# A change to a kernel

A Trainium2 kernel in Tile for eight cores. Each change is traced through the code before it is run; then its result is given, and at the end why.

## The inputs

From the reference program:

~~~python
D_MODEL = 1024
BATCH = 1
SEQ = 1024
DEPTH = 1
N_MIXERS = 2
EXPAND = 2
D_INNER = EXPAND * D_MODEL
SSD_HEAD_DIM = 64
SSD_HEADS = D_INNER // SSD_HEAD_DIM
SSD_GROUPS = 8
SSD_STATE = 128
SSD_CONV = 5
SSD_CHUNK = 128
CONV_DIM = D_INNER + 2 * SSD_GROUPS * SSD_STATE
SSD_IN = D_INNER + CONV_DIM + 2 * SSD_HEADS
POOL_WINDOWS = (2, 4, 8, 16)
POOL_GROUPS = len(POOL_WINDOWS)
POOL_GROUP_DIM = D_INNER // POOL_GROUPS
POOL_IN = 2 * D_INNER
EPS = 1e-6
DT_MIN = 1e-3
DT_MAX = 1e-1
kernel_name = "bidir_ssd_pool_hybrid"
_drawn_inputs = setup_float32
def setup_float32(seed: int = 0) -> dict:
    key = jax.random.key(0)
    ks = jax.random.split(key, 20)
    n_ssd = len(range(0, DEPTH, N_MIXERS))
    n_pool = DEPTH - n_ssd
    f32 = jnp.float32
    x = jax.random.normal(ks[0], (BATCH, SEQ, D_MODEL), f32)
    norm_w = 1.0 + 0.02 * jax.random.normal(ks[1], (DEPTH, D_MODEL), f32)
    ssd_w_in = jax.random.normal(ks[2], (n_ssd, D_MODEL, SSD_IN), f32) * D_MODEL ** -0.5
    ssd_conv_w = jax.random.normal(ks[3], (n_ssd, SSD_CONV, CONV_DIM), f32) * SSD_CONV ** -0.5
    ssd_conv_b = 0.02 * jax.random.normal(ks[4], (n_ssd, CONV_DIM), f32)
    dt0 = jnp.exp(jax.random.uniform(ks[5], (n_ssd, 2, SSD_HEADS), f32,
                                     math.log(DT_MIN), math.log(DT_MAX)))
    ssd_dt_bias = dt0 + jnp.log(-jnp.expm1(-dt0))
    ssd_a_log = jnp.log(jax.random.uniform(ks[6], (n_ssd, 2, SSD_HEADS), f32, 1.0, 16.0))
    ssd_d = 1.0 + 0.1 * jax.random.normal(ks[7], (n_ssd, SSD_HEADS), f32)
    ssd_norm_w = 1.0 + 0.02 * jax.random.normal(ks[8], (n_ssd, D_INNER), f32)
    ssd_w_out = jax.random.normal(ks[9], (n_ssd, D_INNER, D_MODEL), f32) * D_INNER ** -0.5
    pool_w_in = jax.random.normal(ks[10], (n_pool, D_MODEL, POOL_IN), f32) * D_MODEL ** -0.5
    pool_mix_w = jax.random.normal(ks[11], (n_pool, POOL_GROUPS, POOL_GROUP_DIM, POOL_GROUP_DIM),
                                   f32) * POOL_GROUP_DIM ** -0.5
    pool_scale = 1.0 + 0.1 * jax.random.normal(ks[12], (n_pool, D_INNER), f32)
    pool_w_out = jax.random.normal(ks[13], (n_pool, D_INNER, D_MODEL), f32) * D_INNER ** -0.5
    final_norm_w = 1.0 + 0.02 * jax.random.normal(ks[14], (D_MODEL,), f32)
    return {"x": x, "norm_w": norm_w,
            "ssd_w_in": ssd_w_in, "ssd_conv_w": ssd_conv_w, "ssd_conv_b": ssd_conv_b,
            "ssd_dt_bias": ssd_dt_bias, "ssd_a_log": ssd_a_log, "ssd_d": ssd_d,
            "ssd_norm_w": ssd_norm_w, "ssd_w_out": ssd_w_out,
            "pool_w_in": pool_w_in, "pool_mix_w": pool_mix_w, "pool_scale": pool_scale,
            "pool_w_out": pool_w_out, "final_norm_w": final_norm_w}
def setup_float32(seed=0):
    import zlib
    import numpy as np
    out = dict(_drawn_inputs(seed))
    spreads = {}
    factors = {}
    for name, (base, spread) in spreads.items():
        noise = np.random.default_rng([zlib.crc32(name.encode()), seed]).standard_normal(out[name].shape)
        drawn = base * np.exp(spread * noise) if base else spread * noise
        out[name] = __import__('jax').numpy.asarray(drawn.astype(out[name].dtype))
    for name, factor in factors.items():
        out[name] = (out[name] * factor).astype(out[name].dtype)
    return out
def setup_inputs():
    return {k: jnp.asarray(v).astype(jnp.bfloat16) for k, v in setup_float32(0).items()}
~~~

## The kernel

This version passes the check below.

~~~python
from concourse import mybir
import concourse.bass as bass
ALL = ("core_a", "core_b", "hbm")
BF = mybir.dt.bfloat16
F32 = mybir.dt.float32
AF = mybir.ActivationFunctionType
OP = mybir.AluOpType
EPS = 1e-6
GROUPS = [list(range(8))]
def input_shard_spec():
    return {
        "ssd_w_out": (None, None, ALL),
        "ssd_d": (None, ALL),
        "ssd_dt_bias": (None, None, ALL),
        "ssd_a_log": (None, None, ALL),
    }
def kernel(tc, ins, outs):
    nc = tc.nc
    V, G, S, T, SP = nc.vector, nc.gpsimd, nc.scalar, nc.tensor, nc.sync
    x, win, wout = ins["x"], ins["ssd_w_in"], ins["ssd_w_out"]
    convw, convb = ins["ssd_conv_w"], ins["ssd_conv_b"]
    out = outs[0]
    LNEXP = "natural_log_exp_and_others"
    order = [3, 4, 2, 5, 1, 6, 0, 7]
    forder = [0, 7, 1, 6, 2, 5, 3, 4]
    ck = lambda c: slice(128 * c, 128 * c + 128)
    with (
        tc.sbuf_pool(name="const", bufs=1) as cp,
        tc.sbuf_pool(name="big", bufs=1) as bp,
        tc.sbuf_pool(name="work", bufs=3) as wp,
        tc.sbuf_pool(name="rep", bufs=3) as rp,
        tc.sbuf_pool(name="row", bufs=2) as qp,
        tc.psum_pool(name="psA", bufs=5) as pA,
        tc.psum_pool(name="psC", bufs=3) as pC,
        tc.manual_schedule(),
    ):
        ident = cp.tile([128, 128], BF, name="ident")
        masks = cp.tile([128, 2, 128], BF, name="masks")
        smask = cp.tile([128, 2, 128], BF, name="smask")
        ones = cp.tile([128, 128], BF, name="ones")
        epst = cp.tile([128, 1], F32, name="epst")
        nrm = cp.tile([8, 128], BF, name="nrm")
        snrm = cp.tile([16, 128], BF, name="snrm")
        prm = cp.tile([6, 4, 128], BF, name="prm")
        dtb = cp.tile([128, 8], BF, name="dtb")
        alog = cp.tile([128, 8], BF, name="alog")
        drow = cp.tile([128, 4], BF, name="drow")
        xT = bp.tile([128, 8, 1024], BF, name="xT", tag="xT")
        xTn = bp.tile([128, 8, 1024], BF, name="xTn", tag="xTn")
        Wbc = bp.tile([128, 8, 2, 128], BF, name="Wbc", tag="Wbc")
        Wx = bp.tile([128, 8, 256], BF, name="Wx", tag="Wx")
        Wz = bp.tile([128, 8, 256], BF, name="Wz", tag="Wz")
        Wdt64 = bp.tile([128, 8, 2, 32], BF, name="Wdt64")
        Wdt = bp.tile([128, 8, 2, 4], BF, name="Wdt")
        xres = bp.tile([128, 8, 128], BF, name="xres")
        wo = bp.tile([128, 16, 128], BF, name="wo")
        fnw = bp.tile([128, 1024], BF, name="fnw")
        def xload(eng, k):
            eng.dma_start(out=xT[:, k, :], in_=x[0, :, ck(k)], transpose=True)
        V.memset(ones[:], 1.0)
        V.memset(epst[:], EPS)
        def tri(dst, op, pat, mult):
            G.affine_select(out=dst, in_=ones[:], pattern=[[pat, 128]], compare_op=op, fill=0.0,
                            base=0, channel_multiplier=mult)
        wv_ = win[0].rearrange("(k p) c -> p k c", p=128)
        wbc_ = win[0, :, 4096:6144].rearrange("(k p) (b c) -> p k b c", p=128, b=2)
        S.preload_act_table_set(LNEXP)
        for k in range(8):
            xload(SP, k)
        pid_g = G.partition_id()
        G.dma_start(out=nrm[0:8, :], in_=ins["norm_w"][0].rearrange("(k p) -> k p", p=128))
        def wbcload(k0, k1):
            for j in range(2):
                G.dma_start(out=Wbc[:, k0:k1, j], in_=wbc_[:, k0:k1, j, bass.ds(pid_g * 128, 128)])
        wbcload(0, 2)
        tri(ident[:], OP.is_equal, -1, 1)
        wbcload(2, 8)
        G.dma_start(out=Wdt64[:], in_=wv_[:, :, 6144:6208].rearrange("p k (d j) -> p k d j", d=2))
        for q, (o, pt, mu) in enumerate(((OP.is_ge, 1, -1), (OP.is_ge, -1, 1))):
            tri(masks[:, q, :], o, pt, mu)
        for q, (o, pt, mu) in enumerate(((OP.is_gt, -1, 1), (OP.is_gt, 1, -1))):
            tri(smask[:, q, :], o, pt, mu)
        pid_s = SP.partition_id()
        SP.dma_start(out=dtb[:], in_=ins["ssd_dt_bias"][0].flatten().unsqueeze(0).to_broadcast([128, 8]))
        SP.dma_start(out=alog[:], in_=ins["ssd_a_log"][0].flatten().unsqueeze(0).to_broadcast([128, 8]))
        SP.dma_start(out=prm[0:5, 0:2, :], in_=convw[0, :, 2048:4096].rearrange("k (b c) -> k b c", b=2)[:, :, bass.ds(pid_s * 128, 128)])
        SP.dma_start(out=prm[0:5, 2:4, :], in_=convw[0, :, bass.ds(pid_s * 256, 256)].rearrange("k (t p) -> k t p", p=128))
        SP.dma_start(out=prm[5:6, 0:2, :], in_=convb[:, 2048:4096].rearrange("k (b c) -> k b c", b=2)[:, :, bass.ds(pid_s * 128, 128)])
        SP.dma_start(out=prm[5:6, 2:4, :], in_=convb[:, bass.ds(pid_s * 256, 256)].rearrange("k (t p) -> k t p", p=128))
        SP.dma_start(out=drow[:], in_=ins["ssd_d"][:].to_broadcast([128, 4]))
        SP.dma_start(out=snrm[:], in_=ins["ssd_norm_w"][0].rearrange("(k p) -> k p", p=128))
        pre = [bp.tile([128, 1028], BF, name=f"pre{t}") for t in range(4)]
        for t in range(4):
            G.memset(pre[t][:, 0:2], 0.0)
            G.memset(pre[t][:, 1026:1028], 0.0)
        nps = pC.tile([128, 8], BF, name="nps", tag="C")
        T.transpose(nps[:], nrm[:], ident[0:8, 0:8])
        ncol = cp.tile([128, 8], F32, name="ncol")
        V.tensor_copy(ncol[:], nps[:])
        G.tensor_copy(Wdt[:], Wdt64[:, :, :, bass.ds(pid_g * 4, 4)])
        G.dma_start(out=Wx[:], in_=wv_[:, :, bass.ds(pid_g * 256 + 2048, 256)])
        G.dma_start(out=Wz[:], in_=wv_[:, :, bass.ds(pid_g * 256, 256)])
        accBC = [pA.tile([128, 512], F32, name=f"accBC{i}", tag="A") for i in range(4)]
        dtps = pC.tile([128, 8, 8], F32, name="dtps", tag="C")
        ssp = pC.tile([128, 8], F32, name="ssp", tag="C")
        pcol = cp.tile([128, 4, 6], F32, name="pcol")
        pcolb = cp.tile([128, 4, 6], BF, name="pcolb")
        dgw = bp.tile([128, 4, 5, 128], BF, name="dgw", tag="dgw")
        aneg = cp.tile([128, 8], F32, name="aneg")
        sqs = {}
        def dtmm(k):
            for c in range(8):
                T.matmul(dtps[:, c, :], xTn[:, k, ck(c)], Wdt[:, k].rearrange("p a b -> p (a b)"),
                         start=(k == 0 and c == 0), stop=(k == 7), skip_group_check=True)
        def ssmm(k):
            for c in range(8):
                T.matmul(ssp[:, c:c + 1], sqs[k][:, ck(c)], ones[:, 0:1],
                         start=(k == 0 and c == 0), stop=(k == 7), skip_group_check=True)
        for k in range(8):
            sqs[k] = qp.tile([128, 1024], BF, name="sq", tag="sq", bufs=3)
            S.activation(sqs[k][:], xT[:, k, :], AF.Square)
            V.tensor_scalar(xTn[:, k, :], xT[:, k, :], ncol[:, k:k + 1], None, OP.mult)
            for t in range(2):
                for h in range(2):
                    T.matmul(accBC[2 * t + h][:], Wbc[:, k, t, :], xTn[:, k, 512 * h:512 * h + 512],
                             start=(k == 0), stop=(k == 7))
            if k >= 1:
                ssmm(k - 1)
            if k >= 4:
                dtmm(k - 4)
        ssmm(7)
        for k in range(4, 8):
            dtmm(k)
        rl = cp.tile([128, 8], F32, name="rl")
        rlb = cp.tile([128, 8], BF, name="rlb")
        S.activation(rl[:], ssp[:], AF.Ln, scale=1.0 / 1024, bias=epst[:])
        S.activation(rl[:], rl[:], AF.Exp, scale=-0.5)
        V.tensor_copy(rlb[:], rl[:])
        def evac_pre(t, h, ps):
            V.tensor_tensor(pre[t][:, 2 + 512 * h:2 + 512 * h + 512], ps[:], rbc[:, 512 * h:512 * h + 512], OP.mult)
        def xproj(t, h):
            a = pA.tile([128, 512], F32, name="accx", tag="A")
            for k in range(8):
                T.matmul(a[:], Wx[:, k, 128 * t:128 * t + 128], xTn[:, k, 512 * h:512 * h + 512],
                         start=(k == 0), stop=(k == 7))
            return a
        v = cp.tile([128, 8, 8], F32, name="v")
        av = cp.tile([128, 8, 8], F32, name="av")
        dt = cp.tile([128, 8, 8], F32, name="dt")
        dA = cp.tile([128, 8, 8], F32, name="dA")
        ahi = cp.tile([128, 8, 8], BF, name="ahi")
        alo = cp.tile([128, 8, 8], BF, name="alo")
        V.tensor_tensor(v[:], dtps[:], rl[:].unsqueeze(2).to_broadcast([128, 8, 8]), OP.mult)
        V.tensor_tensor(v[:], v[:], dtb[:].unsqueeze(1).to_broadcast([128, 8, 8]), OP.add)
        V.scalar_tensor_tensor(av[:], v[:], -1.0, v[:], OP.mult, OP.max)
        S.activation(av[:], av[:], AF.Exp, scale=-1.0)
        S.activation(av[:], av[:], AF.Ln, bias=1.0)
        S.activation(aneg[:], alog[:], AF.Exp)
        V.tensor_scalar(aneg[:], aneg[:], -1.0, None, OP.mult)
        pps = pC.tile([128, 4, 6], BF, name="pps", tag="C")
        for t in range(4):
            T.transpose(pps[:, t, :], prm[:, t, :], ident[0:6, 0:6])
        ax = {0: xproj(0, 0)}
        rbc = bp.tile([128, 1024], F32, name="rbc")
        for h in range(2):
            rps = pC.tile([128, 4, 128], F32, name="rps", tag="C")
            for j in range(4):
                T.matmul(rps[:, j, :], rlb[:, 4 * h + j:4 * h + j + 1].to_broadcast([128, 128]), ident[:], start=True, stop=True)
            S.copy(rbc[:, 512 * h:512 * h + 512], rps[:].rearrange("p a b -> p (a b)"))
        V.scalar_tensor_tensor(dt[:], v[:], 0.0, av[:], OP.max, OP.add)
        V.tensor_tensor(dA[:], dt[:], aneg[:].unsqueeze(1).to_broadcast([128, 8, 8]), OP.mult)
        V.tensor_copy(ahi[:], dA[:])
        V.tensor_tensor(alo[:], dA[:], ahi[:], OP.subtract)
        V.tensor_copy(pcol[:], pps[:])
        V.tensor_copy(pcolb[:], pps[:])
        scol = cp.tile([128, 16], F32, name="scol")
        res = {}
        Ps = {}
        def re_build(c, eng):
            r = rp.tile([128, 2, 4, 128], BF, name="RE", tag="RE" if eng is G else "REv")
            eng.tensor_tensor(r[:], masks[:].unsqueeze(2).to_broadcast([128, 2, 4, 128]),
                              ahi[:, c, :].rearrange("p (d h) -> p d h", d=2).unsqueeze(3).to_broadcast([128, 2, 4, 128]),
                              OP.mult)
            res[c] = r
        def decay(c):
            r = res[c]
            ep = pC.tile([128, 512], F32, name="ep", tag="C")
            T.matmul(ep[:], smask[:, 0, :], r[:, 0].rearrange("p h l -> p (h l)"), start=True, stop=False)
            T.matmul(ep[:], smask[:, 1, :], r[:, 1].rearrange("p h l -> p (h l)"), start=False, stop=True)
            P = bp.tile([128, 4, 128], BF, name=f"P{c}")
            S.activation(P[:].rearrange("p h l -> p (h l)"), ep[:], AF.Exp)
            Ps[c] = P
        smp = pC.tile([128, 192], F32, name="smp", tag="C")
        sme = cp.tile([128, 192], F32, name="sme")
        wv = cp.tile([128, 8, 4, 4], F32, name="wv")
        decx = bp.tile([128, 6, 8, 64], BF, name="decx")
        xs = {}
        def decays():
            for q, (lt, j0) in enumerate(((masks[:, 0, :], 0), (masks[:, 1, :], 4), (smask[:, 0, :], 0), (smask[:, 1, :], 4))):
                o = smp[:, 32 * q:32 * q + 32].rearrange("p (c h) -> p c h", h=4)
                T.matmul(o, lt, ahi[:, :, j0:j0 + 4], start=True, stop=False)
                T.matmul(o, lt, alo[:, :, j0:j0 + 4], start=False, stop=True)
            dco = smp[:, 128:192].rearrange("p (i j) -> p i j", j=8)
            T.matmul(dco[:, :, 0:4], ones[:], ahi[:, :, 0:4], start=True, stop=False)
            T.matmul(dco[:, :, 0:4], ones[:], alo[:, :, 0:4], start=False, stop=True)
            for i in range(8):
                T.matmul(dco[:, i, 4:8], ones[:], ahi[:, 7 - i, 4:8], start=True, stop=False)
                T.matmul(dco[:, i, 4:8], ones[:], alo[:, 7 - i, 4:8], start=False, stop=True)
            S.activation(sme[:], smp[:], AF.Exp)
        def xs_expand(c):
            w_ = bp.tile([128, 4, 4, 64], BF, name=f"xs{c}")
            G.tensor_copy(w_[:], wv[:, c].unsqueeze(3).to_broadcast([128, 4, 4, 64]))
            xs[c] = w_
        def dec_expand(i):
            G.tensor_copy(decx[:, i - 1], sme[:, 128 + 8 * i:136 + 8 * i].unsqueeze(2).to_broadcast([128, 8, 64]))
        def dgwb(t):
            G.tensor_tensor(dgw[:, t], ident[:].unsqueeze(1).to_broadcast([128, 5, 128]),
                            pcolb[:, t, 0:5].unsqueeze(2).to_broadcast([128, 5, 128]), OP.mult)
        re_build(order[0], G)
        re_build(order[1], V)
        dgwb(0)
        dgwb(1)
        for t in range(2):
            for h in range(2):
                evac_pre(t, h, accBC[2 * t + h])
        re_build(order[2], G)
        ax[1] = xproj(0, 1)
        decays()
        G.tensor_copy(wv[:, :, 0:2, :], dt[:].rearrange("p c (d h) -> p c d h", d=2))
        G.tensor_tensor(wv[:, :, 2:4, :], dt[:].rearrange("p c (d h) -> p c d h", d=2),
                        sme[:, 64:128].rearrange("p (d c h) -> p c d h", d=2, h=4), OP.mult)
        dgwb(2)
        dgwb(3)
        re_build(order[4], G)
        evac_pre(2, 0, ax[0])
        re_build(order[3], V)
        evac_pre(2, 1, ax[1])
        ax[2] = xproj(1, 0)
        decay(order[0])
        decay(order[1])
        ax[3] = xproj(1, 1)
        decay(order[2])
        re_build(order[6], G)
        re_build(order[5], V)
        evac_pre(3, 0, ax[2])
        decay(order[3])
        re_build(order[7], V)
        evac_pre(3, 1, ax[3])
        for i in range(1, 7):
            xs_expand(forder[i - 1])
            dec_expand(i)
        xs_expand(forder[6])
        xs_expand(forder[7])
        act = bp.tile([128, 4, 1024], BF, name="act")
        cpss = {}
        def conv(t, h):
            cps = pA.tile([128, 512], F32, name="cps", tag="A")
            for k in range(5):
                T.matmul(cps[:], dgw[:, t, k, :], pre[t][:, 512 * h + k:512 * h + k + 512],
                         start=(k == 0), stop=(k == 4))
            cpss[t, h] = cps
        def silu(t, h):
            S.activation(act[:, t, 512 * h:512 * h + 512], cpss[t, h][:], AF.Silu, bias=pcol[:, t, 5:6])
        conv(0, 0)
        decay(order[4])
        conv(0, 1)
        decay(order[5])
        conv(1, 0)
        decay(order[6])
        conv(1, 1)
        decay(order[7])
        for t in range(2):
            for h in range(2):
                silu(t, h)
        BT, CT = act[:, 0, :], act[:, 1, :]
        conv(2, 0)
        conv(3, 0)
        Bn = bp.tile([128, 8, 128], BF, name="Bn", tag="Wbc")
        cbs = bp.tile([128, 8, 128], BF, name="cbs")
        cbm = bp.tile([128, 8, 2, 128], BF, name="cbm", tag="dgw2")
        for h in range(2):
            cb = pC.tile([128, 4, 128], F32, name="cb", tag="C")
            for j in range(4):
                T.matmul(cb[:, j, :], BT[:, ck(4 * h + j)], CT[:, ck(4 * h + j)], start=True, stop=True)
            S.copy(cbs[:, 4 * h:4 * h + 4, :], cb[:])
            V.tensor_tensor(cbm[:, 4 * h:4 * h + 4], cbs[:, 4 * h:4 * h + 4, :].unsqueeze(2).to_broadcast([128, 4, 2, 128]),
                            masks[:].unsqueeze(1).to_broadcast([128, 4, 2, 128]), OP.mult)
        silu(2, 0)
        silu(3, 0)
        for h in range(2):
            bps = pC.tile([128, 4, 128], BF, name="bps", tag="C")
            for j in range(4):
                T.transpose(bps[:, j, :], BT[:, ck(4 * h + j)], ident[:])
            S.copy(Bn[:, 4 * h:4 * h + 4, :], bps[:])
        conv(2, 1)
        conv(3, 1)
        silu(2, 1)
        silu(3, 1)
        Drow = drow[:].unsqueeze(2).to_broadcast([128, 4, 64])
        Pm = {}
        def mix(c):
            m = bp.tile([128, 2, 4, 128], BF, name=f"M{c}")
            V.tensor_tensor(m[:], Ps[c][:].unsqueeze(1).to_broadcast([128, 2, 4, 128]),
                            cbm[:, c].unsqueeze(2).to_broadcast([128, 2, 4, 128]), OP.mult)
            Pm[c] = m
        for n in range(4):
            mix(order[n])
        zt = bp.tile([128, 8, 256], BF, name="zt", tag="Wx")
        zps = {}
        def zproj(n):
            zp = pA.tile([128, 2, 256], F32, name="zp", tag="A")
            for j, c in enumerate(order[2 * n:2 * n + 2]):
                for k in range(8):
                    T.matmul(zp[:, j, :], xTn[:, k, ck(c)], Wz[:, k, :], start=(k == 0), stop=(k == 7))
            zps[n] = zp
        def zsilu(n):
            for j, c in enumerate(order[2 * n:2 * n + 2]):
                S.activation(zt[:, c, :], zps[n][:, j, :], AF.Silu, scale=rl[:, c:c + 1])
        xd = bp.tile([128, 8, 4, 64], BF, name="xd")
        def xscale(c):
            xps = pC.tile([128, 2, 128], BF, name="xps", tag="C")
            for t in range(2):
                T.transpose(xps[:, t, :], act[:, 2 + t, ck(c)], ident[:])
            xn = wp.tile([128, 256], BF, name="xn", tag="xn")
            S.copy(xn[:], xps[:].rearrange("p a b -> p (a b)"))
            V.tensor_tensor(
                xs[c][:], xn[:].rearrange("p (h q) -> p h q", h=4).unsqueeze(1).to_broadcast([128, 4, 4, 64]),
                xs[c][:], OP.mult)
            G.tensor_tensor(xd[:, c], xn[:].rearrange("p (h q) -> p h q", h=4), Drow, OP.mult)
        Hs = bp.tile([128, 8, 512], BF, name="Hs")
        def state(i):
            sp = pA.tile([128, 512], F32, name="sp", tag="A")
            T.matmul(sp[:, 0:256], Bn[:, i, :], xs[i][:, 2].rearrange("p h q -> p (h q)"), start=True, stop=True)
            T.matmul(sp[:, 256:512], Bn[:, 7 - i, :], xs[7 - i][:, 3].rearrange("p h q -> p (h q)"), start=True, stop=True)
            if i == 0:
                S.copy(Hs[:, 1, :], sp[:])
            else:
                tmp = wp.tile([128, 512], BF, name="tmp", tag="tmp")
                V.tensor_tensor(tmp[:], Hs[:, i, :], decx[:, i - 1].rearrange("p a b -> p (a b)"), OP.mult)
                V.tensor_tensor(Hs[:, i + 1, :], tmp[:], sp[:], OP.add)
        sps = pC.tile([128, 16], BF, name="sps", tag="C")
        T.transpose(sps[:], snrm[:], ident[0:16, 0:16])
        V.tensor_copy(scol[:], sps[:])
        for n in range(4):
            xscale(forder[2 * n])
            xscale(forder[2 * n + 1])
            zproj(n)
            if n > 0:
                state(n - 1)
            zsilu(n)
        state(3)
        S.preload_act_table_set(LNEXP)
        G.dma_start(out=xres[:], in_=x[0, :, bass.ds(pid_g * 128, 128)].rearrange("(c p) e -> p c e", p=128))
        G.dma_start(out=wo[:], in_=wout[0].rearrange("(k p) e -> p k e", p=128))
        G.dma_start(out=fnw[:], in_=ins["final_norm_w"][:].unsqueeze(0).to_broadcast([128, 1024]))
        G.tensor_tensor(wo[:], wo[:], scol[:].unsqueeze(2).to_broadcast([128, 16, 128]), OP.mult)
        yT = bp.tile([128, 8, 2, 128], BF, name="yT", tag="Wz")
        yA = bp.tile([128, 2, 8, 512], BF, name="yA", tag="xT")
        yB = bp.tile([128, 2, 8, 512], BF, name="yB", tag="xTn")
        hs = bp.tile([128, 8, 128], BF, name="hs")
        hall = [bp.tile([128, 2, 8, 128], BF, name=f"hall{q}") for q in range(4)]
        pieces = [(0, 2), (2, 2), (4, 2), (6, 1), (7, 1)]
        ybuf = [yA[:, 0], yA[:, 1], yB[:, 0], yB[:, 1, :, 0:256], yB[:, 1, :, 256:512]]
        hbuf = [hall[0][:], hall[1][:], hall[2][:], hall[3][:, 0:1], hall[3][:, 1:2]]
        st = {}
        def stA(n):
            c = order[n]
            yo = pA.tile([128, 2, 4, 64], F32, name="yo", tag="A")
            lo, hi = (0 if c > 0 else 1), (2 if c < 7 else 1)
            if c > 0:
                T.matmul(yo[:, 0].rearrange("p h q -> p (h q)"), CT[:, ck(c)], Hs[:, c, 0:256], start=True, stop=True)
            if c < 7:
                T.matmul(yo[:, 1].rearrange("p h q -> p (h q)"), CT[:, ck(c)], Hs[:, 7 - c, 256:512], start=True, stop=True)
            tt = wp.tile([128, 2, 4, 64], BF, name="tt", tag="tt")
            ev = sme[:, 0:64].rearrange("p (d c h) -> p c d h", d=2, h=4)[:, c]
            V.tensor_tensor(tt[:, lo:hi], yo[:, lo:hi], ev[:, lo:hi].unsqueeze(3).to_broadcast([128, hi - lo, 4, 64]), OP.mult)
            yp = pA.tile([128, 256], F32, name="yp", tag="A")
            T.matmul(yp[:], ident[:], xd[:, c].rearrange("p h q -> p (h q)"), start=True, stop=False, skip_group_check=True)
            for d in range(2):
                for h in range(4):
                    T.matmul(yp[:, 64 * h:64 * h + 64], Pm[c][:, d, h, :], xs[c][:, d, h, :],
                             start=False, stop=False, skip_group_check=True)
            st[n] = (tt, yp, lo, hi)
        def stB(n):
            c = order[n]
            tt, yp, lo, hi = st[n]
            for d in range(lo, hi):
                T.matmul(yp[:], ident[:], tt[:, d].rearrange("p h q -> p (h q)"),
                         start=False, stop=(d == hi - 1), skip_group_check=True)
            yg = wp.tile([128, 256], BF, name="yg", tag="yg")
            V.tensor_tensor(yg[:], yp[:], zt[:, c, :], OP.mult)
            ysq = wp.tile([128, 256], BF, name="ysq", tag="ysq")
            ss = wp.tile([128, 1], F32, name="ss", tag="ss")
            S.activation(ysq[:], yg[:], AF.Square, accum_out=ss[:])
            S.activation(ss[:], ss[:], AF.Ln, scale=1.0 / 256, bias=epst[:])
            S.activation(ss[:], ss[:], AF.Exp, scale=-0.5)
            dg = wp.tile([128, 128], BF, name="dg", tag="dg")
            S.activation(dg[:], ident[:], AF.Copy, scale=ss[:])
            st[n] = (yg, dg)
        def stC(n):
            yg, dg = st[n]
            ytp = pC.tile([128, 2, 128], F32, name="ytp", tag="C")
            for t in range(2):
                T.matmul(ytp[:, t, :], yg[:, 128 * t:128 * t + 128], dg[:], start=True, stop=True)
            S.copy(yT[:, n], ytp[:])
        def outp(q):
            n0, m = pieces[q]
            for j in range(m):
                c = order[n0 + j]
                op_ = pC.tile([128, 128], F32, name="op_", tag="C")
                for r in range(8):
                    for t in range(2):
                        T.matmul(op_[:], ybuf[q][:, r, 256 * j + 128 * t:256 * j + 128 * t + 128], wo[:, 2 * r + t, :],
                                 start=(r == 0 and t == 0), stop=(r == 7 and t == 1))
                V.tensor_tensor(hs[:, n0 + j, :], op_[:], xres[:, c, :], OP.add)
        def fin(q):
            n0, m = pieces[q]
            for j in range(m):
                c = order[n0 + j]
                hrow = hbuf[q][:, j].rearrange("p r e -> p (r e)")
                hsq = qp.tile([128, 1024], BF, name="hsq", tag="hsq")
                fs = wp.tile([128, 1], F32, name="fs", tag="fs")
                S.activation(hsq[:], hrow, AF.Square, accum_out=fs[:])
                S.activation(fs[:], fs[:], AF.Ln, scale=1.0 / 1024, bias=epst[:])
                S.activation(fs[:], fs[:], AF.Exp, scale=-0.5)
                ob = qp.tile([128, 1024], BF, name="ob", tag="ob")
                V.tensor_tensor(ob[:], hrow, fnw[:], OP.mult)
                V.tensor_scalar(ob[:], ob[:], fs[:], None, OP.mult)
                SP.dma_start(out=out[0, ck(c), :], in_=ob[:])
        with tc.collective(replica_groups=GROUPS, shared_outs=[yA[:], yB[:]] + [t[:] for t in hall], sems=10) as cc:
            def gather(k, dst, src, pat):
                inc = cc.remote_dma_broadcast_einops(dst, src, remote_sem=cc.sems[k], repeat=pat)
                cc.wait_inc(cc.sems[k], inc, acquire=[dst])
            def gy(q):
                n0, m = pieces[q]
                gather(q, ybuf[q], yT[:, n0:n0 + m].rearrange("p m t l -> p (m t l)"), "R p f -> S p R f")
            def gh(q):
                n0, m = pieces[q]
                gather(5 + q, hbuf[q], hs[:, n0:n0 + m, :], "R p j e -> S p j R e")
            for m in range(10):
                if m < 8:
                    stA(m)
                if 1 <= m < 9:
                    stB(m - 1)
                if m >= 2:
                    stC(m - 2)
                if m in (1, 3, 5):
                    state(4 + m // 2)
                if m in (0, 1, 2, 3):
                    mix(order[4 + m])
                if m in (3, 5, 7):
                    gy((m - 3) // 2)
                if m == 8:
                    gy(3)
                    outp(0)
                    gh(0)
                if m == 9:
                    gy(4)
            outp(1)
            gh(1)
            outp(2)
            gh(2)
            fin(0)
            outp(3)
            gh(3)
            fin(1)
            outp(4)
            gh(4)
            fin(2)
            fin(3)
            fin(4)
~~~

## The check

Each version is built for the chip and then run in the instruction-level simulator with its race detector on. The run must end, and the outputs must be finite and agree with the reference within bounds. A version can fail by a data race, a semaphore race, a deadlock, NaN or inf, wrong values, a read of memory that it has not written, or a refusal by the build. The simulator fills memory that was never written with NaN and refuses most reads of bytes that still belong to an earlier tile. Tile gives a tile its slot at its first write; tiles of one tag take their slots in the order in which the code first writes them, while other ready work may be reordered; a deadlock over slots is found when the kernel is built.

## Change 1, to the kernel above

~~~diff
--- before.py
+++ after.py
@@ -9,7 +9,9 @@
 GROUPS = [list(range(8))]
 def input_shard_spec():
     return {
-        "ssd_w_out": (None, None, ALL),
+        "ssd_w_out": (None, ALL, None),
+        "ssd_norm_w": (None, ALL),
+        "final_norm_w": (ALL,),
         "ssd_d": (None, ALL),
         "ssd_dt_bias": (None, None, ALL),
         "ssd_a_log": (None, None, ALL),
@@ -40,7 +42,7 @@
         ones = cp.tile([128, 128], BF, name="ones")
         epst = cp.tile([128, 1], F32, name="epst")
         nrm = cp.tile([8, 128], BF, name="nrm")
-        snrm = cp.tile([16, 128], BF, name="snrm")
+        snrm = cp.tile([2, 128], BF, name="snrm")
         prm = cp.tile([6, 4, 128], BF, name="prm")
         dtb = cp.tile([128, 8], BF, name="dtb")
         alog = cp.tile([128, 8], BF, name="alog")
@@ -53,8 +55,8 @@
         Wdt64 = bp.tile([128, 8, 2, 32], BF, name="Wdt64")
         Wdt = bp.tile([128, 8, 2, 4], BF, name="Wdt")
         xres = bp.tile([128, 8, 128], BF, name="xres")
-        wo = bp.tile([128, 16, 128], BF, name="wo")
-        fnw = bp.tile([128, 1024], BF, name="fnw")
+        wo = bp.tile([128, 2, 1024], BF, name="wo")
+        fnw = bp.tile([128, 128], BF, name="fnw")
         def xload(eng, k):
             eng.dma_start(out=xT[:, k, :], in_=x[0, :, ck(k)], transpose=True)
         V.memset(ones[:], 1.0)
@@ -74,7 +76,8 @@
                 G.dma_start(out=Wbc[:, k0:k1, j], in_=wbc_[:, k0:k1, j, bass.ds(pid_g * 128, 128)])
         wbcload(0, 2)
         tri(ident[:], OP.is_equal, -1, 1)
-        wbcload(2, 8)
+        for k in range(2, 8, 2):
+            wbcload(k, k + 2)
         G.dma_start(out=Wdt64[:], in_=wv_[:, :, 6144:6208].rearrange("p k (d j) -> p k d j", d=2))
         for q, (o, pt, mu) in enumerate(((OP.is_ge, 1, -1), (OP.is_ge, -1, 1))):
             tri(masks[:, q, :], o, pt, mu)
@@ -89,6 +92,9 @@
         SP.dma_start(out=prm[5:6, 2:4, :], in_=convb[:, bass.ds(pid_s * 256, 256)].rearrange("k (t p) -> k t p", p=128))
         SP.dma_start(out=drow[:], in_=ins["ssd_d"][:].to_broadcast([128, 4]))
         SP.dma_start(out=snrm[:], in_=ins["ssd_norm_w"][0].rearrange("(k p) -> k p", p=128))
+        SP.dma_start(out=fnw[:], in_=ins["final_norm_w"][:].unsqueeze(0).to_broadcast([128, 128]))
+        SP.dma_start(out=wo[:], in_=wout[0].rearrange("(k p) e -> p k e", p=128))
+        SP.dma_start(out=xres[:], in_=x[0, :, bass.ds(pid_s * 128, 128)].rearrange("(c p) e -> p c e", p=128))
         pre = [bp.tile([128, 1028], BF, name=f"pre{t}") for t in range(4)]
         for t in range(4):
             G.memset(pre[t][:, 0:2], 0.0)
@@ -144,6 +150,12 @@
                 T.matmul(a[:], Wx[:, k, 128 * t:128 * t + 128], xTn[:, k, 512 * h:512 * h + 512],
                          start=(k == 0), stop=(k == 7))
             return a
+        rbc = bp.tile([128, 1024], F32, name="rbc")
+        for h in range(2):
+            rps = pC.tile([128, 4, 128], F32, name="rps", tag="C")
+            for j in range(4):
+                T.matmul(rps[:, j, :], rlb[:, 4 * h + j:4 * h + j + 1].to_broadcast([128, 128]), ident[:], start=True, stop=True)
+            (S.copy if h == 0 else V.tensor_copy)(rbc[:, 512 * h:512 * h + 512], rps[:].rearrange("p a b -> p (a b)"))
         v = cp.tile([128, 8, 8], F32, name="v")
         av = cp.tile([128, 8, 8], F32, name="av")
         dt = cp.tile([128, 8, 8], F32, name="dt")
@@ -161,19 +173,13 @@
         for t in range(4):
             T.transpose(pps[:, t, :], prm[:, t, :], ident[0:6, 0:6])
         ax = {0: xproj(0, 0)}
-        rbc = bp.tile([128, 1024], F32, name="rbc")
-        for h in range(2):
-            rps = pC.tile([128, 4, 128], F32, name="rps", tag="C")
-            for j in range(4):
-                T.matmul(rps[:, j, :], rlb[:, 4 * h + j:4 * h + j + 1].to_broadcast([128, 128]), ident[:], start=True, stop=True)
-            S.copy(rbc[:, 512 * h:512 * h + 512], rps[:].rearrange("p a b -> p (a b)"))
         V.scalar_tensor_tensor(dt[:], v[:], 0.0, av[:], OP.max, OP.add)
         V.tensor_tensor(dA[:], dt[:], aneg[:].unsqueeze(1).to_broadcast([128, 8, 8]), OP.mult)
         V.tensor_copy(ahi[:], dA[:])
         V.tensor_tensor(alo[:], dA[:], ahi[:], OP.subtract)
         V.tensor_copy(pcol[:], pps[:])
         V.tensor_copy(pcolb[:], pps[:])
-        scol = cp.tile([128, 16], F32, name="scol")
+        scol = cp.tile([128, 2], F32, name="scol")
         res = {}
         Ps = {}
         def re_build(c, eng):
@@ -216,41 +222,41 @@
         def dgwb(t):
             G.tensor_tensor(dgw[:, t], ident[:].unsqueeze(1).to_broadcast([128, 5, 128]),
                             pcolb[:, t, 0:5].unsqueeze(2).to_broadcast([128, 5, 128]), OP.mult)
-        re_build(order[0], G)
-        re_build(order[1], V)
-        dgwb(0)
-        dgwb(1)
         for t in range(2):
             for h in range(2):
                 evac_pre(t, h, accBC[2 * t + h])
-        re_build(order[2], G)
+        re_build(order[0], G)
+        dgwb(0)
+        re_build(order[1], V)
         ax[1] = xproj(0, 1)
         decays()
+        evac_pre(2, 0, ax[0])
+        re_build(order[3], V)
+        dgwb(1)
+        re_build(order[2], G)
         G.tensor_copy(wv[:, :, 0:2, :], dt[:].rearrange("p c (d h) -> p c d h", d=2))
         G.tensor_tensor(wv[:, :, 2:4, :], dt[:].rearrange("p c (d h) -> p c d h", d=2),
                         sme[:, 64:128].rearrange("p (d c h) -> p c d h", d=2, h=4), OP.mult)
         dgwb(2)
-        dgwb(3)
-        re_build(order[4], G)
-        evac_pre(2, 0, ax[0])
-        re_build(order[3], V)
         evac_pre(2, 1, ax[1])
         ax[2] = xproj(1, 0)
         decay(order[0])
         decay(order[1])
-        ax[3] = xproj(1, 1)
-        decay(order[2])
-        re_build(order[6], G)
         re_build(order[5], V)
         evac_pre(3, 0, ax[2])
+        ax[3] = xproj(1, 1)
+        re_build(order[4], G)
+        dgwb(3)
+        re_build(order[6], V)
         decay(order[3])
+        decay(order[2])
+        evac_pre(3, 1, ax[3])
         re_build(order[7], V)
-        evac_pre(3, 1, ax[3])
+        xs_expand(forder[0])
+        xs_expand(forder[1])
         for i in range(1, 7):
-            xs_expand(forder[i - 1])
             dec_expand(i)
-        xs_expand(forder[6])
-        xs_expand(forder[7])
+            xs_expand(forder[i + 1])
         act = bp.tile([128, 4, 1024], BF, name="act")
         cpss = {}
         def conv(t, h):
@@ -262,13 +268,13 @@
         def silu(t, h):
             S.activation(act[:, t, 512 * h:512 * h + 512], cpss[t, h][:], AF.Silu, bias=pcol[:, t, 5:6])
         conv(0, 0)
+        decay(order[5])
+        conv(0, 1)
         decay(order[4])
-        conv(0, 1)
-        decay(order[5])
         conv(1, 0)
         decay(order[6])
+        decay(order[7])
         conv(1, 1)
-        decay(order[7])
         for t in range(2):
             for h in range(2):
                 silu(t, h)
@@ -303,7 +309,7 @@
             V.tensor_tensor(m[:], Ps[c][:].unsqueeze(1).to_broadcast([128, 2, 4, 128]),
                             cbm[:, c].unsqueeze(2).to_broadcast([128, 2, 4, 128]), OP.mult)
             Pm[c] = m
-        for n in range(4):
+        for n in range(8):
             mix(order[n])
         zt = bp.tile([128, 8, 256], BF, name="zt", tag="Wx")
         zps = {}
@@ -338,8 +344,8 @@
                 tmp = wp.tile([128, 512], BF, name="tmp", tag="tmp")
                 V.tensor_tensor(tmp[:], Hs[:, i, :], decx[:, i - 1].rearrange("p a b -> p (a b)"), OP.mult)
                 V.tensor_tensor(Hs[:, i + 1, :], tmp[:], sp[:], OP.add)
-        sps = pC.tile([128, 16], BF, name="sps", tag="C")
-        T.transpose(sps[:], snrm[:], ident[0:16, 0:16])
+        sps = pC.tile([128, 2], BF, name="sps", tag="C")
+        T.transpose(sps[:], snrm[:], ident[0:2, 0:2])
         V.tensor_copy(scol[:], sps[:])
         for n in range(4):
             xscale(forder[2 * n])
@@ -349,19 +355,16 @@
                 state(n - 1)
             zsilu(n)
         state(3)
+        for t in range(2):
+            V.tensor_scalar(wo[:, t, :], wo[:, t, :], scol[:, t:t + 1], None, OP.mult)
         S.preload_act_table_set(LNEXP)
-        G.dma_start(out=xres[:], in_=x[0, :, bass.ds(pid_g * 128, 128)].rearrange("(c p) e -> p c e", p=128))
-        G.dma_start(out=wo[:], in_=wout[0].rearrange("(k p) e -> p k e", p=128))
-        G.dma_start(out=fnw[:], in_=ins["final_norm_w"][:].unsqueeze(0).to_broadcast([128, 1024]))
-        G.tensor_tensor(wo[:], wo[:], scol[:].unsqueeze(2).to_broadcast([128, 16, 128]), OP.mult)
         yT = bp.tile([128, 8, 2, 128], BF, name="yT", tag="Wz")
-        yA = bp.tile([128, 2, 8, 512], BF, name="yA", tag="xT")
-        yB = bp.tile([128, 2, 8, 512], BF, name="yB", tag="xTn")
-        hs = bp.tile([128, 8, 128], BF, name="hs")
-        hall = [bp.tile([128, 2, 8, 128], BF, name=f"hall{q}") for q in range(4)]
+        part = bp.tile([128, 8, 8, 128], BF, name="part", tag="xTn")
+        recv = bp.tile([128, 8, 8, 128], BF, name="recv", tag="xT")
+        hs = bp.tile([128, 8, 130], BF, name="hs")
+        hall = bp.tile([128, 8, 8, 130], BF, name="hall")
         pieces = [(0, 2), (2, 2), (4, 2), (6, 1), (7, 1)]
-        ybuf = [yA[:, 0], yA[:, 1], yB[:, 0], yB[:, 1, :, 0:256], yB[:, 1, :, 256:512]]
-        hbuf = [hall[0][:], hall[1][:], hall[2][:], hall[3][:, 0:1], hall[3][:, 1:2]]
+        hss = cp.tile([128, 8], F32, name="hss")
         st = {}
         def stA(n):
             c = order[n]
@@ -394,77 +397,88 @@
             S.activation(ysq[:], yg[:], AF.Square, accum_out=ss[:])
             S.activation(ss[:], ss[:], AF.Ln, scale=1.0 / 256, bias=epst[:])
             S.activation(ss[:], ss[:], AF.Exp, scale=-0.5)
-            dg = wp.tile([128, 128], BF, name="dg", tag="dg")
-            S.activation(dg[:], ident[:], AF.Copy, scale=ss[:])
-            st[n] = (yg, dg)
+            st[n] = (yg, ss)
         def stC(n):
-            yg, dg = st[n]
-            ytp = pC.tile([128, 2, 128], F32, name="ytp", tag="C")
+            yg, ss = st[n]
+            ytp = pC.tile([128, 2, 128], BF, name="ytp", tag="C")
             for t in range(2):
-                T.matmul(ytp[:, t, :], yg[:, 128 * t:128 * t + 128], dg[:], start=True, stop=True)
+                T.transpose(ytp[:, t, :], yg[:, 128 * t:128 * t + 128], ident[:])
             S.copy(yT[:, n], ytp[:])
-        def outp(q):
+        def stD(n):
+            yg, ss = st[n]
+            for e in range(2):
+                pp = pA.tile([128, 4, 128], F32, name="pp", tag="A")
+                for t in range(2):
+                    T.matmul(pp[:].rearrange("p r e -> p (r e)"), yT[:, n, t, :], wo[:, t, 512 * e:512 * e + 512], start=(t == 0), stop=(t == 1))
+                if e == 0:
+                    S.activation(part[:, n, 4 * e:4 * e + 4, :], pp[:], AF.Copy, scale=ss[:])
+                else:
+                    V.tensor_scalar(part[:, n, 4 * e:4 * e + 4, :], pp[:], ss[:], None, OP.mult)
+        def hsum(q):
             n0, m = pieces[q]
-            for j in range(m):
-                c = order[n0 + j]
-                op_ = pC.tile([128, 128], F32, name="op_", tag="C")
+            for j in range(n0, n0 + m):
+                c = order[j]
+                hp = pC.tile([128, 128], F32, name="hp", tag="C")
+                T.matmul(hp[:], ident[:], xres[:, c, :], start=True, stop=False)
                 for r in range(8):
-                    for t in range(2):
-                        T.matmul(op_[:], ybuf[q][:, r, 256 * j + 128 * t:256 * j + 128 * t + 128], wo[:, 2 * r + t, :],
-                                 start=(r == 0 and t == 0), stop=(r == 7 and t == 1))
-                V.tensor_tensor(hs[:, n0 + j, :], op_[:], xres[:, c, :], OP.add)
+                    T.matmul(hp[:], ident[:], recv[:, j, r, :], start=False, stop=(r == 7))
+                V.tensor_tensor(hs[:, j, 0:128], hp[:], fnw[:], OP.mult)
+                hsq = wp.tile([128, 128], BF, name="hsq", tag="hsq")
+                S.activation(hsq[:], hp[:], AF.Square, accum_out=hss[:, j:j + 1])
+                V.tensor_copy(hs[:, j, 128:129], hss[:, j:j + 1])
+                V.tensor_tensor(hs[:, j, 129:130], hss[:, j:j + 1], hs[:, j, 128:129], OP.subtract)
         def fin(q):
             n0, m = pieces[q]
-            for j in range(m):
-                c = order[n0 + j]
-                hrow = hbuf[q][:, j].rearrange("p r e -> p (r e)")
-                hsq = qp.tile([128, 1024], BF, name="hsq", tag="hsq")
+            for j in range(n0, n0 + m):
+                c = order[j]
                 fs = wp.tile([128, 1], F32, name="fs", tag="fs")
-                S.activation(hsq[:], hrow, AF.Square, accum_out=fs[:])
+                V.reduce_sum(fs[:], hall[:, j, :, 128:130], axis=mybir.AxisListType.XY)
                 S.activation(fs[:], fs[:], AF.Ln, scale=1.0 / 1024, bias=epst[:])
                 S.activation(fs[:], fs[:], AF.Exp, scale=-0.5)
-                ob = qp.tile([128, 1024], BF, name="ob", tag="ob")
-                V.tensor_tensor(ob[:], hrow, fnw[:], OP.mult)
-                V.tensor_scalar(ob[:], ob[:], fs[:], None, OP.mult)
-                SP.dma_start(out=out[0, ck(c), :], in_=ob[:])
-        with tc.collective(replica_groups=GROUPS, shared_outs=[yA[:], yB[:]] + [t[:] for t in hall], sems=10) as cc:
-            def gather(k, dst, src, pat):
-                inc = cc.remote_dma_broadcast_einops(dst, src, remote_sem=cc.sems[k], repeat=pat)
-                cc.wait_inc(cc.sems[k], inc, acquire=[dst])
-            def gy(q):
+                ob = bp.tile([128, 8, 128], BF, name=f"ob{c}", tag=f"xs{c}")
+                V.tensor_scalar(ob[:], hall[:, j, :, 0:128], fs[:], None, OP.mult)
+                SP.dma_start(out=out[0, ck(c), :], in_=ob[:].rearrange("p r e -> p (r e)"))
+        with tc.collective(replica_groups=GROUPS, shared_outs=[recv[:], hall[:]], sems=10) as cc:
+            def gp(q):
                 n0, m = pieces[q]
-                gather(q, ybuf[q], yT[:, n0:n0 + m].rearrange("p m t l -> p (m t l)"), "R p f -> S p R f")
+                dst = recv[:, n0:n0 + m]
+                inc = cc.remote_dma_broadcast_einops(dst, part[:, n0:n0 + m], remote_sem=cc.sems[q],
+                                                     rearrange="R p j S e -> S p j R e")
+                cc.wait_inc(cc.sems[q], inc, acquire=[dst])
             def gh(q):
                 n0, m = pieces[q]
-                gather(5 + q, hbuf[q], hs[:, n0:n0 + m, :], "R p j e -> S p j R e")
-            for m in range(10):
+                dst = hall[:, n0:n0 + m]
+                inc = cc.remote_dma_broadcast_einops(dst, hs[:, n0:n0 + m, :], remote_sem=cc.sems[5 + q],
+                                                     repeat="R p j e -> S p j R e")
+                cc.wait_inc(cc.sems[5 + q], inc, acquire=[dst])
+            for m in range(11):
                 if m < 8:
                     stA(m)
                 if 1 <= m < 9:
                     stB(m - 1)
-                if m >= 2:
-                    stC(m - 2)
                 if m in (1, 3, 5):
                     state(4 + m // 2)
-                if m in (0, 1, 2, 3):
-                    mix(order[4 + m])
-                if m in (3, 5, 7):
-                    gy((m - 3) // 2)
-                if m == 8:
-                    gy(3)
-                    outp(0)
+                if 2 <= m < 10:
+                    stC(m - 2)
+                if m >= 3:
+                    stD(m - 3)
+                if m in (4, 6, 8):
+                    gp((m - 4) // 2)
+                if m == 9:
+                    gp(3)
+                    hsum(0)
                     gh(0)
-                if m == 9:
-                    gy(4)
-            outp(1)
+                if m == 10:
+                    gp(4)
+            hsum(1)
             gh(1)
-            outp(2)
+            hsum(2)
             gh(2)
             fin(0)
-            outp(3)
+            hsum(3)
             gh(3)
             fin(1)
-            outp(4)
+            hsum(4)
             gh(4)
             fin(2)
             fin(3)
~~~

### Trace

1. The hunks in order.
 - `input_shard_spec`: `ssd_w_out` is split by rows; `ssd_norm_w` and `final_norm_w` become split.
 - `snrm` becomes [2,128], `wo` [128,2,1024], `fnw` [128,128].
 - `wbcload(2, 8)` becomes three loads.
 - `fnw`, `wo`, `xres` load early on SP.
 - The `rbc`/`rps` block moves ahead of `v`; h=1 is copied by V.
 - `scol` becomes [128,2].
 - `evac_pre`, `re_build`, `dgwb`, `decay`, `xs_expand` are reordered; `order[6]` moves from tag RE to REv.
 - All eight `mix` calls run early.
 - `sps` becomes [128,2]; `wo` is scaled by V.
 - `part` takes tag xTn, `recv` tag xT; `hs` and `hall` have 130-wide rows; `hss` is new.
 - `dg` goes; `ss` is kept to a new `stD`; `ytp` is a BF transpose.
 - `hsum` replaces `outp`; `fin` uses sent sums; `ob` takes tag `xs{c}`.
 - Gathers become `gp`/`gh`, semaphores 0–4 and 5–9; the loop has 11 trips.

2. Shards. `ssd_w_out` has 2048 rows, 256 per core, so `"(k p) e -> p k e"` gives k=2: [128,2,1024]. `ssd_norm_w` gives 256 values, [2,128]. `final_norm_w` gives 128. Does row 128t+p match y channel 128t+p of the core? z and x come from columns `pid*256`, and the old code paired rank r with `wo[:, 2 * r + t]`, so channel block 256r belongs to rank r. `scol[:, t]` scales `wo[:, t, :]` row by row. The mapping agrees.

3. Early loads. The `pid_s` offset of `xres` is set before its use. `wo`, `fnw` and `xres` each have their own slot, and are first read at `wo` scaling and in `hsum`. The removed G loads leave no reader without a writer. The three `wbcload` calls cover k 2–3, 4–5, 6–7.

4. C slots around `rps`. Three banks. First writes in order: `nps`, `ssp` (`ssmm(0)` at k=1), `dtps` (`dtmm(0)` at k=4), `rps` h=0, `rps` h=1. Could h=1 need the bank of `dtps`, whose reader `V.tensor_tensor(v[:], dtps[:]...)` now follows V's copy of h=1? That would be a cycle. But `nps` was read by the `ncol` copy, and `ssp` by `S.activation(rl[:], ssp[:], AF.Ln...)`, both earlier; two banks are released for the two tiles. Even in strict turn, h=0 takes `nps` and h=1 takes `ssp`. `pps` then follows the read of `dtps`. Closed by that `rl` line.

5. RE slots, three per tag. RE holds order[0], [2], [4]: no reuse. REv holds 1, 3, 5, then 6, 7. `re_build(order[6], V)` needs one released: `decay(order[1])` stands before it. `re_build(order[7], V)` comes after `decay(order[3])`. `decay(order[4])` and `decay(order[5])` follow both builds. All eight P tiles exist before any `mix`.

6. A slots in the projection part. `accBC` takes four, `ax[0]` the fifth. The four evacuations precede `xproj(0, 1)`; `evac_pre(2, 0, ax[0])` and `(2, 1)` precede `xproj(1, 0)`. `evac_pre(3, 1, ax[3])` precedes `conv(0, 0)`. `rbc` is written before the first `evac_pre`. `dgwb(3)` precedes `conv(3, 0)`. The expansion loop does forder[0], [1], then i=1..6 gives [2]..[7] and decx 0..5: complete.

7. A slots in the tail, five banks. Trip m=3 writes `yo3`, `yp3`, `sp` (state 5), `pp`, `pp`; trip 4 writes `yo4`, `yp4`. `yp3` is read only by `stB(3)`, after `stA(4)` on TensorE. Does `yp4`, the fifth tile after `yp3`, need `yp3`'s bank? In a strict turn of five slots it would, and TensorE would wait on itself. The scheduler instead takes a slot from the pool of free slots at the first write. By `yp4`, the readers of `yo3`, `sp` and both `pp` all stand earlier in the code; only `yp3` and `yo4` are held. Three banks can be released without passing `stA(4)`. The last `pp` of m=10 has no such neighbour. The close rests on that free-pool rule, so it is the least firm step.

8. Lifetimes over three trips. `ss` has three slots; `ss` n is written at m=n+1 and last read in `stD(n)` at m=n+3; `ss` n+3 is first written at m=n+4. For n=0: slot reuse at m=4, last read m=3. `yg` n is read at m=n+2. `st[n]` holds `(yg, ss)` for both stages.

9. Arithmetic of `stD`. `yT[:, n, t, :]` is channels by tokens, from a BF transpose into a BF PSUM tile, 256 contiguous elements. The Trainium skill (PSUM page) says that a 2-byte transpose writes pairs as words; the unit step and even runs here put each element at its own address. The product has tokens on partitions, so the per-token `ss` can scale after the matmul: the same value as scaling `yg` by `dg`. Width is 512 fp32, one bank. S takes e=0, V e=1, from different tiles. Column block 4e+i is destination S, and `part` [8,8,128] has the size of `xTn`. The last `xTn` reader is `zproj(3)`, before the loop.

10. Exchange. `"R p j S e -> S p j R e"` puts rank R's partial for columns of S into `recv[:, j, R]` on S. Readiness: `gp(0)` at m=4 after `stD(1)`; `gp(1)` at 6 after `stD(3)`; `gp(2)` at 8 after `stD(5)`; `gp(3)` at 9 after `stD(6)`; `gp(4)` at 10 after `stD(7)`. Each of the ten semaphores serves one transfer and one wait with `acquire=[dst]`. `recv` is in `shared_outs` as `yA` was, and both old `xT` readers are in the first loop. The form of `rearrange=` is the builder's and its lines are not printed.

11. `hsum`. One group: `xres` starts, eight `recv` terms follow, `stop` at r=7. Both V and S read `hp`: a bank conflict? The Trainium skill's PSUM page makes two readers on one bank × quadrant a collision, yet Tile orders any same-bank pair of two engines within a tile, so none is left unordered. The sum of squares uses `hp` before `fnw`, as the norm needs. Its high part goes in column 128, its remainder in 129, both written before `gh(q)`.

12. `fin`. `reduce_sum` over [8,2] into an F32 tile adds sixteen terms; `scale=1.0 / 1024` matches eight slices of 128. `hall` already carries `fnw`, and columns 0:128 of ranks 0..7 concatenate to 1024. `ob` is 2048 bytes, as `xs{c}`; that tile's last readers are `stA` and `state(6)` at m=5. Rounding is new for eight BF partials and `hs`, each at BF size; no systematic error follows.

13. Space. `hs` grows by 32 bytes and `hall` by 256, while `fnw` shrinks by 1792, and `dg` and two 4096-byte row buffers go. The total falls.

14. Weighing. Shapes, channel mapping, semaphores and the early moves close. The riskiest new access is the `pp` pair in tag A beside the held `yp`; it is closed by `yo`, `sp` and `pp` having all their readers ahead of `stA(m+1)`, under allocation from free slots. The residual fault would be a deadlock at `yp4`. The forecast is a pass.

Verdict before the run: it passes the check (chance of passing: 75 in 100).

### Result

The version passed the check.

## Why change 1 passed

A near version produced NaN or inf:

~~~text
concourse.bass_interp.WorkerFailure: Worker process crashed during simulation: 3 (exit code 1), 4 (exit code 1)
Worker 3 raised bass_rust.NonfiniteError: hs_862 has 2 nan elements, 0.006009615384615385%
(The other workers' errors are in this exception's `raised`, and on stderr.)
~~~

From that version to this one:

~~~diff
--- before.py
+++ after.py
@@ -365,4 +365,5 @@
         hall = bp.tile([128, 8, 8, 130], BF, name="hall")
         pieces = [(0, 2), (2, 2), (4, 2), (6, 1), (7, 1)]
+        hss = cp.tile([128, 8], F32, name="hss")
         st = {}
         def stA(n):
@@ -424,5 +425,7 @@
                 V.tensor_tensor(hs[:, j, 0:128], hp[:], fnw[:], OP.mult)
                 hsq = wp.tile([128, 128], BF, name="hsq", tag="hsq")
-                S.activation(hsq[:], hp[:], AF.Square, accum_out=hs[:, j, 128:130].bitcast(F32))
+                S.activation(hsq[:], hp[:], AF.Square, accum_out=hss[:, j:j + 1])
+                V.tensor_copy(hs[:, j, 128:129], hss[:, j:j + 1])
+                V.tensor_tensor(hs[:, j, 129:130], hss[:, j:j + 1], hs[:, j, 128:129], OP.subtract)
         def fin(q):
             n0, m = pieces[q]
@@ -430,5 +433,5 @@
                 c = order[j]
                 fs = wp.tile([128, 1], F32, name="fs", tag="fs")
-                V.reduce_sum(fs[:], hall[:, j, :, 128:130].bitcast(F32).rearrange("p r o -> p (r o)"), axis=mybir.AxisListType.X)
+                V.reduce_sum(fs[:], hall[:, j, :, 128:130], axis=mybir.AxisListType.XY)
                 S.activation(fs[:], fs[:], AF.Ln, scale=1.0 / 1024, bias=epst[:])
                 S.activation(fs[:], fs[:], AF.Exp, scale=-0.5)
~~~

The place most likely to break is the sum of squares that rides in `hs`, a BF tile, beside the 128 outputs. The pass holds because `V.tensor_copy(hs[:, j, 128:129], hss[:, j:j + 1])` stores the F32 sum rounded to BF, and the next line stores the remainder. Both are ordinary finite BF numbers. `reduce_sum` over `hall[:, j, :, 128:130]` adds eight such pairs, so nearly the whole sum survives.

The near version wrote raw F32 bits there: `accum_out=hs[:, j, 128:130].bitcast(F32)`. The low 16 bits of a good F32 are arbitrary; read as BF, an all-ones exponent with a nonzero mantissa is a NaN.

The message fits: 2 NaN in 0.006009615 % means 33280 elements, which is 128 × 2 × 130, a two-chunk piece of `hs`. The reader is therefore likely the `gh` send of such a piece. With 256 sums in it and about one low half in 256 having that exponent, two is plausible.

The message does not state the rule, but its element count fits BF elements, that is, values judged in the dtype in which an instruction reads them. A copy that only moves those bits should be harmless on a chip (not run).

The trace in hindsight. Step 7's free-slot close and step 11's "Its high part goes in column 128, its remainder in 129" carry the forecast. Step 11 records the split but not that it keeps raw F32 halves out of a BF tile, and step 14 names the `pp` pair as riskiest.

Step 7 is false in "only `yp3` and `yo4` are held": the reader of `yo4`, the `tt` multiply in `stA`, stands before `yp4`'s first write, so only `yp3` has a reader still to come, and four banks can be released. Its conclusion stands.

Step 12 is false in calling the rounding of `hs` new: `hs` was a BF tile before the change too, and it now takes the product with `fnw`, so the former separate rounding of that product in `ob` is gone. The rounding of the eight partials is new, as the step says.

Step 7 rests on builder behaviour, and step 10 on the unprinted `rearrange=` form; the pass settles both for this build and simulator.

To carry over. When an F32 value is carried through a BF buffer by `bitcast` and sent on, check in which dtype each reader sees the bytes: the low half can read as NaN in the simulator, while a rounded part plus its remainder stays finite.
